# Transformer block: gated conv and recurrent mixer, expert lookup, attention, feed-forward

A Trainium2 kernel in Tile, and a series of changes to it. Each change is traced through the code, then its result is given.

The kernel runs `first` (adaptive norm, input projection, convolutions, recurrence, output projection), `peer` (expert lookup over 128 blocks of experts, dense for 384 tokens and by gathered rows for the other 128) and `second` (attention and feed-forward). Weights arrive by DMA as `raw` tiles and are split into float32r high and low parts, and `mm3` forms each product from three TensorE matmuls in PSUM. `ada_part` and `ada_sum` build the six modulation vectors in `self.ada`, which later stages read as per-partition scalars. Tiles come from pools whose tags rotate over a fixed number of slots. Tile derives every semaphore from the reads and writes, and `after` only adds scheduling edges without a wait.

## The inputs

The reference program's inputs, by name, type and shape:

~~~text
x: float32 [1, 512, 1024]
c: float32 [1, 1024]
w_ada: float32 [1, 1024, 6144]
b_ada: float32 [1, 6144]
norm1_g: float32 [1, 1024]
w_in: float32 [1, 1024, 2560]
conv_a_w: float32 [1, 3, 512]
conv_b_w: float32 [1, 4, 512]
conv_b_b: float32 [1, 512]
w_r: float32 [1, 8, 64, 64]
b_r: float32 [1, 8, 64]
w_i: float32 [1, 8, 64, 64]
b_i: float32 [1, 8, 64]
lru_lambda: float32 [1, 8, 64]
gn_a: float32 [1, 512]
gn_b: float32 [1, 512]
w_out: float32 [1, 1024, 1024]
norm2_g: float32 [1, 1024]
w_q: float32 [1, 1024, 1024]
sub_keys: float32 [1, 8, 2, 128, 64]
expert_u: float32 [1, 16384, 1024]
expert_v: float32 [1, 16384, 1024]
final_g: float32 [1024]
positions_2: int32 [1, 512]
norm_mix_g_2: float32 [1, 1024]
w_in_2: float32 [1, 1024, 4008]
b_forget_2: float32 [1, 8]
q_a_norm_g_2: float32 [1, 256]
w_q_up_2: float32 [1, 256, 768]
kv_a_norm_g_2: float32 [1, 128]
w_kv_up_2: float32 [1, 128, 1024]
w_branch_a_2: float32 [1, 512, 1024]
w_branch_b_2: float32 [1, 512, 1024]
b_gate_2: float32 [1, 2048]
w_out_2: float32 [1, 1024, 1024]
norm_ffn_g_2: float32 [1, 1024]
w_ffn_gate_2: float32 [1, 1024, 2816]
w_ffn_up_2: float32 [1, 1024, 2816]
w_ffn_down_2: float32 [1, 2816, 1024]
norm_final_g_2: float32 [1024]
~~~

## The kernel

This version passes the check below. Parts that the changes do not touch are left out, as marked.

~~~python
from contextlib import ExitStack
import numpy as np
import concourse.bass as bass
import concourse.tile as tile
from concourse import mybir
F32 = mybir.dt.float32
F32R = mybir.dt.float32r
F16 = mybir.dt.float16
I32 = mybir.dt.int32
U32 = mybir.dt.uint32
AF = mybir.ActivationFunctionType
ALU = mybir.AluOpType
AX = mybir.AxisListType
PSUM = bass.MemoryType.PSUM
DRAM = bass.MemoryType.DRAM
P = 128
T = 512
D = 1024
KT = D // P
TD = 384
RING = 22
SP = 66
U_EVERY = 3.5
G_EVERY = 4
W_ACT = 1.0
W_BOTH = 4.3
W_V = 1.9
LAST = 3
NE = 128
TB = 16
NTB = TD // TB
W_IN = (0, 1, 4, 5, 2, 3, 6, 7, 8, 9)
HEADS = {7: (0, 4, 5, 6, 7), 16: (1, 2), 19: (3,)}
GATE_A = (1, 4, 5, 7)
GATE_B = (1, 3, 5, 6)
EPS = 1e-6
NEG = -3.0e38
FF = 2816
FT = FF // P
ROWS = [16 // (a + 1) for a in range(16)]
STARTS = [sum(ROWS[:a]) for a in range(16)]
NCAND = sum(ROWS)
VECS = [("c", 8), ("b_ada", 48), ("norm1", 8), ("norm2", 8), ("final", 8), ("tap_a", 12), ("tap_b", 16),
# ... lines 44 to 46 left out
VOFF = {}
# ... lines 48 to 51 left out
NV = _o
class K:
    def __init__(self, tc, a, ctx):
        self.tc, self.nc, self.a, self.ctx = tc, tc.nc, a, ctx
    def pool(self, name, bufs=1, space=None, ctx=None, side=None):
        kw = {} if space is None else {"space": space}
        if side:
            kw["side"] = side
        if space is not DRAM:
            kw["reuse_waits"] = "tile"
        return (ctx or self.ctx).enter_context(self.tc.tile_pool(name=name, bufs=bufs, **kw))
    def v(self, name, i=0, n=1):
        o, w = VOFF[name]
        return self.vec[:, o + i:o + i + n]
    def after(self, ins, before):
        self.tc.add_manual_dep(ins.ins, before.ins.name, mybir.DependencyInfo(
            mybir.DependencyClass.NoSync, mybir.DependencyReason.SCHED_ONLY), reason="pace")
    def split(self, hi, lo, src, eng=None):
        self.nc.scalar.activation(hi, src, AF.Copy)
        (eng or self.nc.vector).tensor_tensor(lo, src, hi.bitcast(F32), op=ALU.subtract)
    def wload(self, src, cols):
        raw = self.rawp.tile([P, 2048], F32, name="raw")
        self.nc.sync.dma_start(raw[:, :cols], src)
        return raw
    def wsplit(self, raw, pool=None, name=None, bufs=2, eng=None):
        cols = raw.shape[1]
        if pool is None:
            hi = self.whp.tile([P, 1024], F32R, name="whi")
            lo = self.wlp.tile([P, 1024], F32R, name="wlo")
        else:
            hi, lo = [pool.tile([P, cols], F32R, name=name + x, bufs=bufs) for x in "hl"]
        self.split(hi[:, :cols], lo[:, :cols], raw, eng)
        return hi, lo
    def mm3(self, out, trip, start=True, stop=True):
        nc = self.nc
        n = len(trip)
        first = None
        for i, (wh, wl, xh, xl) in enumerate(trip):
            ins = nc.tensor.matmul(out, wh, xh, start=start and i == 0, stop=False)
            first = first or ins
            nc.tensor.matmul(out, wh, xl, start=False, stop=False)
            nc.tensor.matmul(out, wl, xh, start=False, stop=stop and i == n - 1)
        return first
    def proj(self, blocks, kt, xh, xl, fn, psp, nb=256, m=P, tag="mm", ntok=T, behind=(), pre=None, eng=None, order=None):
        n = 0
        xh, xl = [x if isinstance(x, list) else [x[:, k] for k in range(kt)] for x in (xh, xl)]
        for i, src in enumerate(blocks):
            raw = pre if i == 0 and pre is not None else self.wload(src, kt * nb)
            g = max(1, 1024 // nb)
            ws = []
            for k0 in range(0, kt, g):
                kn = min(g, kt - k0)
                h, l = self.wsplit(raw[:, k0 * nb:(k0 + kn) * nb], eng=eng)
                ws += [(h[:, i * nb:(i + 1) * nb], l[:, i * nb:(i + 1) * nb]) for i in range(kn)]
            for j in range(nb // m):
                ps = psp(n) if callable(psp) else psp.tile([P, T], F32, name="mm", tag=tag)
                s = slice(j * m, (j + 1) * m)
                first = self.mm3(ps[:m, :ntok], [(ws[k][0][:, s], ws[k][1][:, s], xh[k][:, :ntok], xl[k][:, :ntok])
                                                 for k in order or range(kt)])
                if n < len(behind):
                    self.after(first, behind[n])
                fn(n, ps)
                n += 1
    def stat(self, st, sq, first, last, tts=range(T // P)):
        nc = self.nc
        for tt in tts:
            ins = nc.tensor.matmul(st[:, tt:tt + 1], sq[:, tt * P:(tt + 1) * P], self.ones[:, :1],
                             start=first and tt == 0, stop=last and tt == tts[-1], skip_group_check=True)
        return ins
    def sumsq(self, st, n, src, acc, sq, eng=None):
        nc = self.nc
        sq = acc if n == 0 else sq
        nc.scalar.activation(sq, src, AF.Square)
        if 0 < n < KT - 1:
            (eng or nc.vector).tensor_tensor(acc, acc, sq, op=ALU.add)
        if n >= KT - 2:
            self.stat(st, acc if n < KT - 1 else sq, n == KT - 2, n == KT - 1)
    def rstd(self, out, st, n):
        nc = self.nc
        nc.vector.tensor_scalar(out, st, 1.0 / n, EPS, op0=ALU.mult, op1=ALU.add)
        nc.vector.reciprocal(out, out)
        nc.scalar.activation(out, out, AF.Sqrt)
    def bcast(self, out, tok, tts=range(T // P)):
        for tt in tts:
            ins = self.nc.tensor.transpose(out[:, tt * P:(tt + 1) * P], tok[:, tt:tt + 1].to_broadcast([P, P]),
                                           self.ident)
        return ins
    def build(self):
# ... lines 140 to 145 left out
        self.vec = cp.tile([P, NV], F32, name="vec")
        nc.sync.dma_start(self.vec, a["vec"])
        self.ones = cp.tile([P, P], F32, name="ones")
        nc.vector.memset(self.ones, 1.0)
        jp = cp.tile([P, P], I32, name="jp")
        nc.gpsimd.iota(jp, pattern=[[1, P]], base=0, channel_multiplier=-1)
        self.ident = cp.tile([P, P], F32, name="ident")
        nc.vector.tensor_scalar(self.ident, jp, 0.0, None, op0=ALU.is_equal)
        self.ada = cp.tile([P, 6, KT], F32, name="ada")
        self.A1 = cp.tile([P, KT], F32, name="A1")
        self.A2 = cp.tile([P, KT], F32, name="A2")
        dp = self.pool("x1d", 1, DRAM)
        self.x1d = dp.tile([P, KT, T], F32, name="x1d")
        self.csd = dp.tile([P, T], F32, name="csd")
        self.resd = dp.tile([P, KT, T], F32, name="resd")
        self.hh = hp.tile([P, KT, T], F32R, name="hh")
        self.hl = hp.tile([P, KT, T], F32R, name="hl")
        self.rt = cp.tile([P, 3, 4], F32, name="rt")
        self.fm = cp.tile([P, KT], F32, name="fm")
        nc.vector.tensor_tensor(self.fm, self.v("final", 0, 8), self.v("nmix", 0, 8), op=ALU.mult)
        self.h2g = cp.tile([P, D], F32, name="h2g")
        self.first()
        self.peer()
        self.second()
    def log1p(self, out, e, s, s2, acc):
        nc = self.nc
        nc.vector.tensor_scalar(acc, e, 2.0, None, op0=ALU.add)
        nc.vector.reciprocal(acc, acc)
        nc.vector.tensor_tensor(s, e, acc, op=ALU.mult)
        nc.vector.tensor_tensor(s2, s, s, op=ALU.mult)
        nc.vector.tensor_scalar(acc, s2, 2.0 / 17, 2.0 / 15, op0=ALU.mult, op1=ALU.add)
        for n in (13, 11, 9, 7, 5, 3, 1):
            nc.vector.tensor_tensor(acc, acc, s2, op=ALU.mult)
            nc.vector.tensor_scalar(acc, acc, 2.0 / n, None, op0=ALU.add)
        nc.vector.tensor_tensor(out, acc, s, op=ALU.mult)
    def first(self):
        nc, tc, a = self.nc, self.tc, self.a
        with ExitStack() as ctx:
            sp = self.pool("f1", 1, ctx=ctx)
            wk = self.pool("f2", 2, ctx=ctx)
            xres = self.pool("x0", 1, None, ctx, "right").tile([P, KT, T], F32, name="xres")
            psp = self.pool("fps", 3, PSUM, ctx)
            pst = self.pool("fst", 1, PSUM, ctx)
            psr = self.pool("fpr", 2, PSUM, ctx)
            hh, hl = self.hh, self.hl
            y = sp.tile([P, 8, T], F32, name="y")
            rg = sp.tile([P, 4, T], F32, name="rg")
            ig = sp.tile([P, 4, T], F32, name="ig")
            th = sp.tile([P, 4, T], F32, name="th")
            def ada_part(part, bufs=None):
                acc = wk.tile([P, D], F32, name="acc", bufs=1) if part else \
                    rg[:, :2].rearrange("p a t -> p (a t)")
                for q in range(4):
                    if bufs is None:
                        raw = (th, rg, ig)[(4 * part + q) % 3]
                    else:
                        raw = bufs[q] if q < len(bufs) else self.rawp.tile([P, 4, T], F32, name="raw")
                    raw = raw.rearrange("p a t -> p (a t)")
                    (nc.gpsimd if bufs is None else nc.sync).dma_start(
                        raw.rearrange("p (k n) -> p k n", k=2), a["w_ada"][part, :, 2 * q:2 * q + 2])
                    for k in range(2):
                        s = raw[:, k * D:(k + 1) * D]
                        sc = cact[:, 2 * q + k:2 * q + k + 1]
                        if bufs is None:
                            nc.scalar.activation(s if q or k else acc, s, AF.Copy, scale=sc)
                            if q or k:
                                nc.gpsimd.tensor_tensor(acc, acc, s, op=ALU.add)
                        elif q or k:
                            self.row = nc.vector.scalar_tensor_tensor(acc, s, sc, acc, op0=ALU.mult, op1=ALU.add)
                        else:
                            nc.vector.tensor_scalar(acc, s, sc, None, op0=ALU.mult)
                return lambda *order: ada_sum(part, acc, *order)
            def ada_sum(part, acc, order=None):
                ps = pst.tile([P, KT], F32, name="adp")
                for j0, j1 in ((0, 2), (2, KT)) if part == 0 else ((0, KT),):
                    for j in range(j0, j1):
                        ins = nc.tensor.matmul(ps[:, j:j + 1], acc[:, j * P:(j + 1) * P], self.ones[:, :1],
                                               start=True, stop=True)
                        if order and j == 0:
                            self.after(ins, order)
                    ins = nc.vector.tensor_tensor(self.ada[:, part, j0:j1], ps[:, j0:j1],
                                                  self.v("b_ada", part * 8 + j0, j1 - j0), op=ALU.add)
                    self.row = self.row if j0 else ins
            cact = sp.tile([P, KT], F32, name="cact")
            nc.scalar.activation(cact, self.v("c", 0, 8), AF.Silu)
            for k in range(0, KT, 4):
                nc.sync.dma_start(xres[:, k:k + 4], a["xT"][:, k:k + 4])
            ada_part(1, [y[:, :4], y[:, 4:], rg, ig])()
            nc.vector.scalar_tensor_tensor(self.A1, self.ada[:, 1], 1.0, self.v("norm1", 0, 8),
                                           op0=ALU.add, op1=ALU.mult)
            st = pst.tile([P, 4], F32, name="st")
            sacc = sp.tile([P, T], F32, name="sacc")
            for k in range(KT):
                self.sumsq(st, k, xres[:, k], sacc, wk.tile([P, T], F32, name="sq"), nc.gpsimd)
            rt = sp.tile([P, 4], F32, name="rt")
            self.rstd(rt, st, D)
            R1 = psr.tile([P, T], F32, name="R", tag="R")
# ... lines 243 to 256 left out
            pre = self.rawp.tile([P, 2048], F32, name="raw")
            first = nc.sync.dma_start(pre, a["w_in"][W_IN[0]])
            nl = sp.tile([P, 8, 4], F32, name="nl")
# ... lines 260 to 270 left out
            wrh = sp.tile([P, 8 * P], F32R, name="wrh")
            wrl = sp.tile([P, 8 * P], F32R, name="wrl")
            self.split(wrh, wrl, wri, nc.gpsimd)
            sel = sp.tile([P, 2], F32, name="sel")
# ... lines 275 to 278 left out
            def conv(out, xp, taps, n, bias=None):
                if bias is None:
                    nc.vector.tensor_scalar(out, xp[:, n - 1:n - 1 + T], taps[:, n - 1:n], None, op0=ALU.mult)
                else:
                    nc.vector.tensor_scalar(out, xp[:, n - 1:n - 1 + T], taps[:, n - 1:n], bias,
                                            op0=ALU.mult, op1=ALU.add)
                for k in range(n - 1):
                    nc.vector.scalar_tensor_tensor(out, xp[:, k:k + T], taps[:, k:k + 1], out,
                                                   op0=ALU.mult, op1=ALU.add)
            def zfn(n, ps):
                if n < 4:
                    xp = wk.tile([P, T + 3], F32, name="xp")
                    nc.vector.memset(xp[:, :3], 0.0)
                    nc.scalar.activation(xp[:, 3:], ps, AF.Copy)
                    xh = wk.tile([P, T], F32, name="xh")
                    conv(xh, xp, self.v("tap_b", 4 * n, 4), 4, self.v("conv_b", n))
                    xhh = wk.tile([P, T], F32R, name="xhh")
                    xhl = wk.tile([P, T], F32R, name="xhl")
                    self.split(xhh, xhl, xh)
                    for g, (dst, b) in enumerate(((rg, "b_r"), (ig, "b_i"))):
                        pr = psr.tile([P, T], F32, name="pr", tag="R")
                        w = slice((g * 4 + n) * P, (g * 4 + n + 1) * P)
                        self.mm3(pr, [(wrh[:, w], wrl[:, w], xhh, xhl)])
                        nc.scalar.activation(dst[:, n], pr, AF.Sigmoid, bias=self.v(b, n))
                    nc.vector.tensor_tensor(ig[:, n], ig[:, n], xh, op=ALU.mult)
                    if n == 3:
                        lru()
                elif n < 8:
                    ge = wk.tile([P, T], F32, name="ge")
                    nc.scalar.activation(ge, ps, AF.Gelu_apprx_tanh)
                    nc.vector.tensor_tensor(y[:, n], y[:, n], ge, op=ALU.mult)
                    if n in HEADS:
                        head_stats(HEADS[n])
                else:
                    c, w = divmod(n - 8, 3)
                    if w == 0:
                        gcs[c] = wk.tile([P, T], F32, name="gc")
                        nc.scalar.activation(gcs[c], ps, AF.Copy)
                    elif w == 1:
                        xp = wk.tile([P, T + 3], F32, name="xp")
                        nc.vector.memset(xp[:, :2], 0.0)
                        nc.vector.tensor_tensor(xp[:, 2:2 + T], gcs[c], ps, op=ALU.mult)
                        cv = wk.tile([P, T], F32, name="cv")
                        conv(cv, xp, self.v("tap_a", 3 * c, 3), 3)
                        gcs[c] = cv
                    else:
                        nc.vector.tensor_tensor(y[:, c], gcs[c], ps, op=ALU.mult)
                        if n in HEADS:
                            head_stats(HEADS[n])
            def lru():
# ... lines 329 to 332 left out
                for c in range(4):
                    a2 = wk.tile([P, T], F32, name="a2")
# ... lines 335 to 341 left out
            def head_stats(cs):
                n = len(cs)
                hs = pst.tile([P, n, 4, 2], F32, name="hs", tag="hs", bufs=1)
                for i, c in enumerate(cs):
                    sq = wk.tile([P, T], F32, name="sq")
                    nc.scalar.activation(sq, y[:, c], AF.Square)
                    for tt in range(4):
                        nc.tensor.matmul(hs[:, i, tt], sq[:, tt * P:(tt + 1) * P], sel, start=True, stop=True)
                r = wk.tile([P, n, 4, 2], F32, name="hr")
                self.rstd(r, hs, 64)
                for i, c in enumerate(cs):
                    rr = wk.tile([P, 4, 2, 64], F32, name="hrr")
                    nc.scalar.activation(rr, r[:, i, :, :, None].to_broadcast([P, 4, 2, 64]), AF.Copy)
                    R = psr.tile([P, T], F32, name="R", tag="R")
                    for tt in range(4):
                        nc.tensor.transpose(R[:, tt * P:(tt + 1) * P], rr[:, tt].rearrange("p h d -> p (h d)"),
                                            self.ident)
                    g = self.v("gn_a", c) if c < 4 else self.v("gn_b", c - 4)
                    nc.vector.scalar_tensor_tensor(y[:, c], y[:, c], g, R, op0=ALU.mult, op1=ALU.mult)
            for i in W_IN:
                self.proj([a["w_in"][i]], KT, hh, hl, lambda n, ps: zfn(2 * i + n, ps), psp,
                          pre=pre if i == W_IN[0] else None,
                          eng=nc.gpsimd if i in W_IN[:2] else None)
                if i == 1:
                    for part in (2, 4, 3):
                        ada_part(part)()
                    part5 = ada_part(5)
            nc.vector.scalar_tensor_tensor(self.A2, self.ada[:, 4], 1.0, self.v("norm2", 0, 8),
                                           op0=ALU.add, op1=ALU.mult)
            for c in range(KT):
                self.split(hh[:, c], hl[:, c], y[:, c])
            st2 = pst.tile([P, 4], F32, name="st2", tag="st")
            def ofn(n, ps):
                nc.vector.scalar_tensor_tensor(xres[:, n], ps, self.ada[:, 2, n:n + 1], xres[:, n],
                                               op0=ALU.mult, op1=ALU.add)
                self.sumsq(st2, n, xres[:, n], sacc, wk.tile([P, T], F32, name="sq"))
            self.proj([a["w_out"][i] for i in range(4)], KT, hh, hl, ofn, psp,
                      order=(4, 5, 6, 7, 0, 1, 2, 3))
            nc.sync.dma_start(self.x1d, xres)
            rt2 = sp.tile([P, 4], F32, name="rt2")
            self.rstd(rt2, st2, D)
            R2 = psr.tile([P, T], F32, name="R", tag="R")
            part5(self.bcast(R2, rt2))
            hg = th[:, :2].rearrange("p a (b t) -> p (a b) t", t=P)
            for k in range(KT):
                t = wk.tile([P, T], F32, name="t")
                nc.vector.scalar_tensor_tensor(t, xres[:, k], self.A2[:, k:k + 1], R2, op0=ALU.mult, op1=ALU.mult)
                b = self.ada[:, 3, k:k + 1]
                nc.scalar.activation(hh[:, k], t, AF.Identity, bias=b)
                nc.vector.scalar_tensor_tensor(hl[:, k], t, b, hh[:, k].bitcast(F32), op0=ALU.add, op1=ALU.subtract)
                if TD < T:
                    nc.vector.tensor_scalar(hg[:, k], t[:, TD:], b, None, op0=ALU.add)
                    if k % 4 == 3:
                        tp = psr.tile([P, T], F32, name="tp", tag="R")
                        for j in range(4):
                            nc.tensor.transpose(tp[:, j * P:(j + 1) * P], hg[:, k - 3 + j], self.ident)
                        nc.scalar.activation(self.h2g[:, (k - 3) * P:(k + 1) * P], tp, AF.Copy)
    def topk(self, tile_i, sc, tkp, consts, res):
        nc = self.nc
        stc, wtc, btc = consts
        s1 = tkp.tile([P, 16, 16], F32, name="s1")
        ix = tkp.tile([P, 16, 16], U32, name="ix")
# ... lines 404 to 418 left out
        cand = tkp.tile([P, 8, NCAND], F32, name="cand")
# ... lines 420 to 427 left out
        bv = tkp.tile([P, 8, 16], F32, name="bv")
        bp = tkp.tile([P, 8, 16], U32, name="bp")
# ... lines 430 to 441 left out
        e = tkp.tile([P, 16, 8], F32, name="e")
# ... lines 443 to 445 left out
        sm = tkp.tile([P, 8], F32, name="sm")
# ... lines 447 to 450 left out
        pos = tkp.tile([P, 16, 8], F16, name="pos")
        nc.vector.tensor_copy(pos, bp.rearrange("p h k -> p k h"))
        ij = tkp.tile([P, 2, 16, 8], F16, name="ij")
        nc.vector.tensor_copy(ij, ix.rearrange("p (h c) r -> p c r h", c=2))
        di = tkp.tile([P, 16, 8], F16, name="di")
# ... lines 456 to 459 left out
        ge = tkp.tile([P, 16, P], F16, name="ge")
        nc.vector.tensor_tensor(ge, pf[:, None, :].to_broadcast([P, 16, P]), stc, op=ALU.is_ge)
        m = tkp.tile([P, 16, P], F16, name="m")
        def tree(out):
            for n in (8, 4, 2):
                nc.vector.tensor_tensor(m[:, :n], m[:, :n], m[:, n:2 * n], op=ALU.add)
            nc.vector.tensor_tensor(out, m[:, 0], m[:, 1], op=ALU.add)
        def by_head(x):
            return x[:, :, None, :].to_broadcast([P, 16, 16, 8])
# ... lines 469 to 474 left out
        bb = tkp.tile([P, P], F16, name="bb")
# ... lines 476 to 483 left out
    def peer(self):
        nc, tc, a = self.nc, self.tc, self.a
        hh, hl = self.hh, self.hl
        NT = TD // P
        with ExitStack() as ctx:
            gd = self.pool("gdram", 1, DRAM, ctx)
            gdram = gd.tile([NTB, P, P, TB], F32, name="gdram")
# ... lines 491 to 496 left out
            def u_step(e, eng=None):
                if e % 2 == 0:
                    uraw[0] = self.wload(a["uT"][e // 2], 2048)
                z = (e % 2) * D
                hi, lo = (w.rearrange("p (k n) -> p k n", k=KT) for w in self.wsplit(uraw[0][:, z:z + D], eng=eng))
                ps = pact.tile([P, TD], F32, name="act")
                self.mm3(ps, [(hi[:, k], lo[:, k], hh[:, k, :TD], hl[:, k, :TD]) for k in range(KT)])
                if e < SP:
                    r = pers.tile([P, TD], F32, name="sp", bufs=2)
                    nc.scalar.activation(r, ps, AF.Gelu)
                    nc.sync.dma_start(actd[e], r)
                else:
                    r = rp.tile([P, TD], F32, name="ring", bufs=RING)
                    nc.scalar.activation(r, ps, AF.Gelu)
                    ring[e] = r
            def act(e):
                if e >= SP:
                    return ring.pop(e)
                r = pers.tile([P, TD], F32, name="sp", bufs=2)
                nc.sync.dma_start(r, actd[e])
                return r
            gres = {n: pers.tile([P, P], F32, name="gr" + n) for n in "ijg"}
            gidx = pers.tile([P, P], I32, name="gidx")
            dots = pers.tile([P, P], F32, name="dots")
            grp = self.pool("grow", 3, ctx=ctx)
            coef = [None]
            acc = [None]
            def behind(ins):
                if coef[0] is not None:
                    self.after(ins, coef[0])
            def gather(n, k):
                row = grp.tile([P, D], F32, name="row")
                nc.gpsimd.indirect_dma_start(out=row, out_offset=None, in_=a[n],
                                             in_offset=bass.IndirectOffsetOnAxis(ap=gidx[:, k:k + 1], axis=0))
                return row
            def gsteps():
                for k in range(P):
                    row = gather("eu", k)
                    behind(nc.vector.scalar_tensor_tensor(row, row, 1.0, self.h2g, op0=ALU.mult, op1=ALU.mult,
                                                          accum_out=dots[:, k:k + 1]))
                    yield
                nc.scalar.activation(dots, dots, AF.Gelu)
                nc.vector.tensor_tensor(dots, dots, gres["g"], op=ALU.mult)
                for k in range(P):
                    row = gather("ev", k)
                    if k == 0:
                        nc.vector.tensor_scalar(acc[0], row, dots[:, k:k + 1], None, op0=ALU.mult)
                    else:
                        behind(nc.vector.scalar_tensor_tensor(acc[0], row, dots[:, k:k + 1], acc[0], op0=ALU.mult,
# ... lines 546 to 548 left out
            actd = gd.tile([max(SP, 1), P, TD], F32, name="actd")
            scd = gd.tile([T // P, P, 16 * P], F32, name="scd")
            with ExitStack() as pctx:
# ... lines 552 to 554 left out
                kh = kp.tile([P, 8, 256], F32R, name="kh")
                kl = kp.tile([P, 8, 256], F32R, name="kl")
                raw = self.wload(a["keys"], 2048)
                self.split(kh.rearrange("p a b -> p (a b)"), kl.rearrange("p a b -> p (a b)"), raw)
                qh = kp.tile([P, 8, T], F32R, name="qh")
                ql = kp.tile([P, 8, T], F32R, name="ql")
                def qfn(n, ps):
                    self.split(qh[:, n], ql[:, n], ps)
                self.proj([a["w_q"][i] for i in range(4)], KT, hh, hl, qfn, pps, tag="pps")
                tr = stp.tile([P, 4, T], F32, name="tr", tag="scst")
# ... lines 565 to 567 left out
                hpi = kp.tile([P, 1], F32, name="hpi")
# ... lines 569 to 571 left out
                for tt in reversed(range(T // P)):
                    s = slice(tt * P, (tt + 1) * P)
                    sc = stp.tile([P, 16 * P], F32, name="scst")
                    for hp in range(4):
                        ps = pps.tile([P, T], F32, name="scp", tag="pps")
# ... lines 577 to 582 left out
            with ExitStack() as pctx:
# ... lines 584 to 589 left out
                stc = kp.tile([P, 16, P], F16, name="stc")
                wtc = kp.tile([P, 16, P], F16, name="wtc")
                btc = kp.tile([P, 16, P], F16, name="btc")
# ... lines 593 to 596 left out
                io32 = kp.tile([P, P], I32, name="io32")
                nc.gpsimd.iota(io32, pattern=[[1, P]], base=0, channel_multiplier=0)
                iota4 = kp.tile([P, P, 4], F16, name="iota4")
                nc.vector.tensor_copy(iota4, io32[:, :, None].to_broadcast([P, P, 4]))
                def scores(tt):
                    sc = scp.tile([P, 16, P], F32, name="sc")
                    nc.sync.dma_start(sc.rearrange("p a b -> p (a b)"), scd[tt])
                    return sc
                def gates(tt, res):
                    pt = pps.tile([P, 3, P], F32, name="pt", tag="pps")
                    for n, x in enumerate("ijg"):
                        nc.tensor.transpose(pt[:, n], res[x], self.ident)
                    it = tkp.tile([P, 2, P], F16, name="it", bufs=2)
                    nc.vector.tensor_copy(it, pt[:, :2])
                    gs = tkp.tile([P, P], F32, name="gs", bufs=2)
                    nc.vector.tensor_scalar(gs, pt[:, 2], 2048.0, None, op0=ALU.mult)
                    gt = tkp.tile([P, 2, P], F16, name="gt", bufs=2)
# ... lines 614 to 616 left out
                    for b in range(P // TB):
                        stage = ohp.tile([P, P, TB], F32, name="stage")
                        for half in range(2):
                            t0 = b * TB + half * 8
                            def bc(x):
                                return x[:, t0:t0 + 8].rearrange("p (g t) -> p g t", t=4)[:, :, None, :] \
                                    .to_broadcast([P, 2, P, 4])
                            io = iota4[:, None].to_broadcast([P, 2, P, 4])
                            oj, oi, oa = [ohp.tile([P, 2, P, 4], F16, name=x) for x in ("oj", "oi", "oa")]
# ... lines 626 to 629 left out
                            for q in range(2):
                                ps = pgs.tile([P, 4, P], F32, name="pg")
# ... lines 632 to 639 left out
                def chain():
# ... lines 641 to 643 left out
                    for n, tt in enumerate(order):
                        res = gres if tt == NT else {n: tkp.tile([P, P], F32, name="tr" + n, bufs=2) for n in "ijg"}
# ... lines 646 to 650 left out
                        else:
                            gf = tkp.tile([P, P], F32, name="gf")
# ... lines 653 to 658 left out
                for cost in chain():
                    due += cost
                    if self.early >= 0:
                        owed += cost
                        while owed > G_EVERY and self.early < P:
                            owed -= G_EVERY
                            next(gs)
                            self.early += 1
                    while due > U_EVERY and todo:
                        due -= U_EVERY
                        u_step(todo.pop(0), nc.gpsimd)
                for e in todo:
                    u_step(e, nc.gpsimd)
            epi = self.pool("epi", 1, ctx=ctx)
            vp = self.pool("vp", 2, ctx=ctx)
            pout = self.pool("pout", 1, PSUM, ctx)
            outs = [[pout.tile([P, 512], F32, name=f"po{tt}{d}") for tt in range(NT)] for d in range(2)]
            vraw = {}
            G = {}
            late = []
            def v_step(e):
# ... lines 680 to 682 left out
                if e % 8 == 0:
                    G[0] = vp.tile([P, NTB, 8, TB], F32, name="G")
                    nc.sync.dma_start(G[0], gdram[:, :, e:e + 8, :].rearrange("b j i t -> j b i t"))
                c = vp.tile([P, TD], F32, name="cf")
                coef[0] = nc.vector.tensor_tensor(c.rearrange("p (b t) -> p b t", t=TB),
                                                  act(e).rearrange("p (b t) -> p b t", t=TB),
                                                  G[0][:, :, e % 8, :], op=ALU.mult)
                ch = vp.tile([P, TD], F32R, name="ch", bufs=LAST)
                cl = vp.tile([P, TD], F32R, name="cl", bufs=LAST)
                self.split(ch, cl, c)
                vh, vl = self.wsplit(vraw[0][:, z:z + D])
                def half(d):
                    w = slice(d * 512, (d + 1) * 512)
                    for tt in range(NT):
                        s = slice(tt * P, (tt + 1) * P)
                        self.mm3(outs[d][tt], [(ch[:, s], cl[:, s], vh[:, w], vl[:, w])],
                                 start=e == 0, stop=e == NE - 1)
# ... lines 700 to 702 left out
                else:
                    late.append(half)
            acc[0] = epi.tile([P, D], F32, name="acc")
            total = SP * W_ACT + (NE - RING - SP) * W_BOTH + RING * W_V
            at, done = 0.0, self.early
            left = 2 * P - done
            for e in range(NE):
# ... lines 710 to 713 left out
                while done < self.early + left * at / total:
                    next(gs, None)
                    done += 1
            for _ in gs:
                pass
            rctx.close()
            self.x2 = x2 = {}
            ot = []
            def evac(d):
                ot.clear()
                for tt in range(NT):
                    o = epi.tile([P, 512], F32, name="ot", bufs=2 * NT)
                    self.evac = nc.scalar.activation(o, outs[d][tt], AF.Copy)
                    ot.append(o)
                if TD < T:
                    ot.append(acc[0][:, d * 512:(d + 1) * 512])
            def turn(k):
                x1 = x2[k] = epi.tile([P, T], F32, name="x1", bufs=6)
                nc.sync.dma_start(x1, self.x1d[:, k])
                tp = pact.tile([P, T], F32, name="tpo", tag="act")
                for tt in range(T // P):
                    nc.tensor.transpose(tp[:, tt * P:(tt + 1) * P], ot[tt][:, (k % 4) * P:(k % 4 + 1) * P],
                                        self.ident)
                nc.vector.scalar_tensor_tensor(x2[k], tp, self.ada[:, 5, k:k + 1], x1,
                                               op0=ALU.mult, op1=ALU.add)
                fm = self.fm[:, k:k + 1]
                nc.scalar.activation(hh[:, k], x2[k], AF.Copy, scale=fm)
                nc.vector.scalar_tensor_tensor(hl[:, k], x2[k], fm, hh[:, k].bitcast(F32),
                                               op0=ALU.mult, op1=ALU.subtract)
                nc.sync.dma_start(self.resd[:, k], x2[k])
            evac(0)
            todo = list(range(4))
            for n, half in enumerate(late):
                half(1)
                while todo and len(todo) > 4 - 4 * (n + 1) // (LAST - 1):
# ... lines 749 to 776 left out
    def attend(self, q, k, v, nq, scale, bias, out, row, pools):
# ... lines 778 to 780 left out
        for qt in range(nq):
            n = (qt + 1) * P
            s = slice(qt * P, n)
            S = pss.tile([P, T], F32, name="S")
# ... lines 785 to 787 left out
            lg = wk.tile([P, T], F32, name="lg", bufs=5)
            sm = wk.tile([P, 4], F32, name="sm", bufs=5)
# ... lines 790 to 796 left out
            pt = pst.tile([P, 4, P], F32, name="pt", tag="pt")
# ... lines 798 to 800 left out
        o = psv.tile([P, T], F32, name="o", tag="o")
# ... lines 802 to 808 left out
    def second(self):
        nc, tc, a = self.nc, self.tc, self.a
        hh, hl, x2 = self.hh, self.hl, self.x2
        NQ = T // P
        dr = self.pool("sdram", 1, DRAM)
        n8d = dr.tile([8, T], F32, name="n8d")
        gated = dr.tile([16, P, T], F32, name="gated")
        up = self.pool("sU", 1, None, None, "right")
        with ExitStack() as octx:
# ... lines 818 to 825 left out
            def unit(tag):
                return up.tile([P, 4, T], F32, name="u" + tag, tag=tag)
            def bank(n):
                pool, tag = ((pss, "S"), (psm, "mm"), (pss, "S"), (psg, "g"), (pst, "pt"), (pst, "pt"))[n % 6]
                return pool.tile([P, T], F32, name="mm", tag=tag)
            cs = op.tile([P, T], F32, name="cs")
            nc.sync.dma_start(cs, self.csd)
            E = op.tile([P, 96], F32, name="E")
            nc.vector.tensor_copy(E, self.ident[:, :96])
            nc.vector.tensor_copy(E[96:, 64:96], self.ident[96:, 96:])
            mA = op.tile([P, T], F32, name="mA")
            mB = op.tile([P, T], F32, name="mB")
# ... lines 838 to 853 left out
            st = psx.tile([P, 2, NQ], F32, name="st", tag="x")
# ... lines 855 to 864 left out
            Rr = op.tile([P, T], F32, name="Rr")
            Rp = psx.tile([P, T], F32, name="Rp", tag="x")
# ... lines 867 to 870 left out
            cqn = [op.tile([P, 2, T], F32R, name=f"cqn{i}") for i in range(2)]
            ckn = [op.tile([P, T], F32R, name=f"ckn{i}") for i in range(2)]
            ks = [[op.tile([P, T], F32R, name=f"k{i}{n}") for i in range(2)] for n in range(2)]
            c8, n8 = ub[:8, 2], ub[:8, 3]
            cT = op.tile([P, NQ, 8], F32, name="cT")
            yf = op.tile([P, 4, T], F32, name="yf")
            def rope(t, ps):
                nc.vector.tensor_tensor(t, cs, ps, op=ALU.mult)
                o = psx.tile([P, T], F32, name="ro", tag="x")
                nc.tensor.matmul(o[:96], E, t, start=True, stop=True)
                return o
            cqs = []
            def norm(tiles, g, n, dst):
                st = psv.tile([P, 4], F32, name="stn", tag="o")
# ... lines 885 to 888 left out
                r = wk.tile([P, 4], F32, name="nr")
                self.rstd(r, st, n)
                R = psv.tile([P, T], F32, name="Rn", tag="o")
# ... lines 892 to 896 left out
            def forget(sp):
                z = ua[:8, 3]
                nc.vector.tensor_scalar(z, sp[:8], self.v("b_forget")[:8], None, op0=ALU.add)
                p = psx.tile([P, NQ, 8], F32, name="zT", tag="x")
# ... lines 901 to 908 left out
                p = psx.tile([P, T], F32, name="lf", tag="x")
# ... lines 910 to 915 left out
                p = psx.tile([P, NQ, 8], F32, name="cTp", tag="x")
# ... lines 917 to 939 left out
            def gate_tiles():
                def fn(n, ps):
                    t = wk.tile([P, T], F32, name="gt", tag="t3", bufs=3)
                    nc.vector.tensor_tensor(t, Rr, ps, op=ALU.mult)
                    nc.sync.dma_start(gated[gi[0]], t)
                    gi[0] += 1
                for i in range(8):
                    self.proj([a["w_in2"][8 + i]], KT, hh, hl, fn, psg, tag="g", behind=self.anchor)
                    yield
# ... lines 949 to 959 left out
            def qk(dst, scale):
                def fn(n, ps):
                    t = wk.tile([P, T], F32, name="qt", tag="t3", bufs=3)
                    nc.vector.scalar_tensor_tensor(t, ps, scale, Rr, op0=ALU.mult, op1=ALU.mult)
                    self.split(dst[n][0], dst[n][1], t)
                return fn
            def va_proj(blk):
# ... lines 967 to 971 left out
                for tt in range(NQ):
# ... lines 973 to 975 left out
                    t = wk.tile([P, 256], F32, name="vt", tag="t3", bufs=3)
                    nc.vector.tensor_scalar(t, ps[:, :256], rt[:, 2, tt:tt + 1], None, op0=ALU.mult)
                    self.split(va[blk][0][:, tt], va[blk][1][:, tt], t)
            for half in range(2):
# ... lines 980 to 986 left out
                for h in range(4 * half, 4 * half + 4):
                    pr, row = h // 2, 64 * (h % 2)
                    pq = pr - 2 * half
                    if h == 0:
                        nb = psx.tile([P, T], F32, name="nb", tag="x")
                        nc.tensor.matmul(nb, self.ident[:8, h:h + 1].to_broadcast([8, P]), n8, start=True, stop=True)
                    else:
                        nb = wk.tile([P, T], F32, name="nb")
                        nc.sync.dma_start(nb, n8d[h:h + 1].to_broadcast([P, T]))
                    def bias(qt, b):
                        n = (qt + 1) * P
                        nc.vector.scalar_tensor_tensor(b[:, :n], nb[:, :n], cT[:, qt, h:h + 1], mA[:, T - n:],
                                                       op0=ALU.add, op1=ALU.add)
                        return b[:, :n]
# ... lines 1001 to 1019 left out
            for tt in range(NQ):
                s = slice(tt * P, (tt + 1) * P)
                ps = psm.tile([P, T], F32, name="mm")
                self.mm3(ps, [(ckn[0][:, s], ckn[1][:, s], h[:, :512], l[:, :512])])
                self.split(vb[0][:, tt], vb[1][:, tt], ps)
            for hd in range(8):
# ... lines 1026 to 1028 left out
                ps = psm.tile([P, T], F32, name="mm")
# ... lines 1030 to 1036 left out
                ps = psm.tile([P, T], F32, name="mm")
# ... lines 1038 to 1078 left out
        Rp = psv.tile([P, T], F32, name="xR", tag="o")
        self.bcast(Rp, self.rt[:, 0])
        nc.scalar.activation(Rx, Rp, AF.Copy)
        st = psx.tile([P, 4], F32, name="fst", tag="x")
        def ofn(n, ps):
            r = ur[:, n % 2]
            nc.sync.dma_start(r, self.resd[:, n])
            nc.vector.scalar_tensor_tensor(r, r, self.v("final", n), Rx, op0=ALU.mult, op1=ALU.mult)
            nc.vector.tensor_tensor(hm[n], r, ps, op=ALU.add)
            self.sumsq(st, n, hm[n], us[:, 2], us[:, n % 2])
            g = self.v("nffn", n)
            nc.scalar.activation(hh[:, n], hm[n], AF.Copy, scale=g)
            nc.vector.scalar_tensor_tensor(hl[:, n], hm[n], g, hh[:, n].bitcast(F32),
                                           op0=ALU.mult, op1=ALU.subtract)
# ... lines 1093 to 1095 left out
        rt = tp.tile([P, 4], F32, name="frt")
        self.rstd(rt, st, D)
        Rp = psv.tile([P, T], F32, name="fR", tag="o")
        self.bcast(Rp, rt)
        Rf = tp.tile([P, T], F32, name="Rf")
        nc.scalar.activation(Rf, Rp, AF.Copy)
        slots = [u[:, i].bitcast(F32R) for u in [unit(x) for x in ("ph", "pl", "0", "1", "2", "3")] for i in range(4)]
        slots += [tp.tile([P, T], F32R, name=f"ah{i}") for i in range(2 * FT - len(slots))]
        ah = [slots[::2], slots[1::2]]
        sil = [None, None]
        def gfn(n, ps):
            t = wk.tile([P, T], F32, name="ft", bufs=3)
            nc.vector.tensor_tensor(t, Rf, ps, op=ALU.mult)
            if n % 2 == 0:
                sil[1] = nc.scalar.activation(t, t, AF.Silu)
                sil[0] = t
            else:
                nc.vector.tensor_tensor(t, t, sil[0], op=ALU.mult)
                self.split(ah[0][n // 2], ah[1][n // 2], t)
        self.proj([a["w_gu"][i] for i in range(FT)], KT, hh, hl, gfn, bank)
        st3 = psx.tile([P, 4], F32, name="ost", tag="x")
        sacc = tp.tile([P, T], F32, name="sacc")
        rt3 = tp.tile([P, 4], F32, name="ort")
        wd = [tp.tile([P, 3 * P], F32R, name=f"wd{i}") for i in range(2)]
        self.after(nc.scalar.activation(rt3, self.ones[:, :4], AF.Sqrt), sil[1])
        def down(ps, w, half, k0, k1, s):
            h, l = w
            return self.mm3(ps[:, s], [(h[:, (k - k0) * P:(k - k0 + 1) * P], l[:, (k - k0) * P:(k - k0 + 1) * P],
                                 ah[0][half * 11 + k][:, s], ah[1][half * 11 + k][:, s]) for k in range(k0, k1)],
                     start=half == 0 and k0 == 0, stop=half == 1 and k0 == 8)
        def groups(n, own=None):
            for half in range(2):
                raw = self.wload(a["w_dn"][n, half], 1408)
                for k0, k1 in ((0, 8), (8, 11)):
                    w = own if own and half and k0 else None
                    if w:
                        self.split(w[0], w[1], raw[:, k0 * P:k1 * P])
                    yield w or self.wsplit(raw[:, k0 * P:k1 * P]), half, k0, k1
        for n in range(KT - 1):
# ... lines 1135 to 1138 left out
            self.sumsq(st3, n, hm[n], sacc, wk.tile([P, T], F32, name="sq"))
        n = KT - 1
        sq = wk.tile([P, T], F32, name="sq")
        hs = [slice(0, T // 2), slice(T // 2, T)]
        pss2 = [bank(n + i) for i in range(2)]
        def finish(i):
            s, tts = hs[i], range(2 * i, 2 * i + 2)
            nc.vector.tensor_tensor(hm[n][:, s], hm[n][:, s], pss2[i][:, s], op=ALU.add)
            nc.scalar.activation(sq[:, s], hm[n][:, s], AF.Square)
            marks.append(self.stat(st3, sq, False, True, tts))
            self.rstd(rt3[:, 2 * i:2 * i + 2], st3[:, 2 * i:2 * i + 2], D)
            R3 = psv.tile([P, T], F32, name="oR", tag="o")
            marks.append(self.bcast(R3, rt3, tts))
            return R3
        def scale(i, R3):
            s = hs[i]
            for k in range(KT):
                nc.vector.scalar_tensor_tensor(hm[k][:, s], hm[k][:, s], self.v("nfin", k), R3[:, s],
                                               op0=ALU.mult, op1=ALU.mult)
                if k % 2:
                    nc.sync.dma_start(a["out"][k - 1:k + 1, :, s].rearrange("k p t -> p k t"),
                                      uv[k // 4][:, k % 4 - 1:k % 4 + 1, s])
        gs = list(groups(n, wd))
        marks = []
        for i in range(2):
# ... lines 1164 to 1167 left out
            scale(i, finish(i))
def _blocks(w, nb):
    k, n = w.shape
    return np.ascontiguousarray(w.reshape(k // P, P, n // nb, nb).transpose(2, 1, 0, 3)).reshape(n // nb, P, -1)
def _cols(v):
    return np.asarray(v).reshape(-1, P).T
INV_FREQ = [1.0, 0.5623413324356079, 0.3162277638912201, 0.17782793939113617, 0.10000000149011612,
# ... lines 1175 to 1177 left out
def layout(i):
# ... lines 1179 to 1183 left out
    def put(name, m):
        c, w = VOFF[name]
        vec[:m.shape[0], c:c + w] = m
# ... lines 1187 to 1206 left out
    put("invf", np.tile(np.asarray(INV_FREQ, f), 8)[:, None])
# ... lines 1208 to 1251 left out
def kernel(**inputs):
# ... lines 1253 to 1256 left out
    aps = {n: nc.dram_tensor(f"in_{n}_dram", x.shape, mybir.dt.from_np(x.dtype), kind="ExternalInput").ap()
           for n, x in arrays.items()}
    aps["out"] = nc.dram_tensor("out_0_dram", (KT, P, T), F32, kind="ExternalOutput").ap()
# ... lines 1260 to 1266 left out
~~~

## The check

Each version is built for the chip and then run in the instruction-level simulator with its race detector on. The run must end, and the outputs must be finite and agree with the reference within bounds. A version can fail by a data race (a PSUM bank conflict among them), a semaphore race, a deadlock, NaN or inf, wrong values, a read of memory that it has not written, or a refusal by the build. The simulator fills memory that was never written with NaN and refuses most reads of bytes that still belong to an earlier tile. Tile gives a tile its slot at its first write; tiles of one tag take their slots in the order in which the code first writes them, while other ready work may be reordered; a deadlock over slots is found when the kernel is built.

## Change 1, to the kernel above

~~~diff
--- before.py
+++ after.py
@@ -381,7 +381,7 @@
             rt2 = sp.tile([P, 4], F32, name="rt2")
             self.rstd(rt2, st2, D)
             R2 = psr.tile([P, T], F32, name="R", tag="R")
-            part5(self.bcast(R2, rt2))
+            self.bcast(R2, rt2)
             hg = th[:, :2].rearrange("p a (b t) -> p (a b) t", t=P)
             for k in range(KT):
                 t = wk.tile([P, T], F32, name="t")
~~~

The change stops calling `part5` after the `bcast` of `rt2` into `R2`, so the closure that `ada_part(5)` returned is kept but never run. Two things are to be checked: whether `self.ada[:, 5]` is still written before `turn` reads it, and whether the scaling loop over `k` gets a complete `R2` from the bare `bcast` call.

`ada_part(5)` is called in the `i == 1` pass of the `W_IN` loop. It loads `a["w_ada"]` and sums eight scaled rows into `acc`, then returns `lambda *order: ada_sum(part, acc, *order)`. The write to `self.ada[:, part, j0:j1]` stands inside `ada_sum`, so it happens only when that closure is called. Parts 2, 4 and 3 call it at once through `ada_part(part)()`. For part 5 the call was the edited line: `part5` is a local name of `first`, and all lines of `first` after its assignment are printed. The eight columns of `self.ada[:, 5]` therefore stay unwritten.

`bcast` runs four transposes, one per `tt`, each filling 128 of the 512 columns of `R2`. Its return value only served as a scheduling mark. Tile makes the vector reads of `R2` wait for all four, so this place holds.

Each `turn(k)` passes `self.ada[:, 5, k:k + 1]` as the scalar of the `scalar_tensor_tensor` that makes `x2[k]`. That read takes bytes of `ada` that were never written.

Verdict: it reads memory that it has not written, or goes out of bounds.

Result: the version read memory that it had not written, or went out of bounds.

~~~text
RuntimeError: Attempt to read data for sbuf tensor ada_78 (id: 10) accessed memory that's uninitialized
~~~

## Change 2, to the kernel above

~~~diff
--- before.py
+++ after.py
@@ -519,6 +519,7 @@
             gidx = pers.tile([P, P], I32, name="gidx")
             dots = pers.tile([P, P], F32, name="dots")
             grp = self.pool("grow", 3, ctx=ctx)
+            more = []
             coef = [None]
             acc = [None]
             def behind(ins):
@@ -670,6 +671,7 @@
                 for e in todo:
                     u_step(e, nc.gpsimd)
             epi = self.pool("epi", 1, ctx=ctx)
+            more.append(self.pool("grow2", 6, ctx=ctx))
             vp = self.pool("vp", 2, ctx=ctx)
             pout = self.pool("pout", 1, PSUM, ctx)
             outs = [[pout.tile([P, 512], F32, name=f"po{tt}{d}") for tt in range(NT)] for d in range(2)]
@@ -717,18 +719,25 @@
             for _ in gs:
                 pass
             rctx.close()
+            halves = []
+            def place():
+                if not halves:
+                    row = more[0].tile([P, D], F32, name="row")
+                    halves.extend((row[:, :512], row[:, 512:]))
+                return halves.pop(0)
+            ots = [[place() for tt in range(NT)] for d in range(2)]
             self.x2 = x2 = {}
             ot = []
             def evac(d):
                 ot.clear()
                 for tt in range(NT):
-                    o = epi.tile([P, 512], F32, name="ot", bufs=2 * NT)
+                    o = ots[d][tt]
                     self.evac = nc.scalar.activation(o, outs[d][tt], AF.Copy)
                     ot.append(o)
                 if TD < T:
                     ot.append(acc[0][:, d * 512:(d + 1) * 512])
             def turn(k):
-                x1 = x2[k] = epi.tile([P, T], F32, name="x1", bufs=6)
+                x1 = x2[k] = place()
                 nc.sync.dma_start(x1, self.x1d[:, k])
                 tp = pact.tile([P, T], F32, name="tpo", tag="act")
                 for tt in range(T // P):
~~~

The change opens a six-slot pool `grow2` and takes the `ot` and `x1` tiles as 512-column halves of its rows through `place`, instead of from `epi`. Two things are to be checked: whether every row beyond the sixth gets a slot whose earlier halves have had their last read, and whether the order in which `evac` and `turn` first write the rows leaves no wait cycle.

`place` hands out columns `:512` and `512:` of a `[P, D]` row, so one row serves two requests. `ots` takes 2 × 3 halves, since `NT` is 384 / 128 = 3: rows 1 to 3. `turn` takes one half for each of `KT` = 8 values of `k`: rows 4 to 7. With six slots, only the row of `k` = 6 and 7 must wait for a slot. Row 1 holds `ots[0][0]` and `ots[0][1]`, written by `evac(0)` and transposed by `turn(0)` to `turn(3)`. Those transposes need `ot`, `self.ident` and a `tpo` bank, and nothing of row 7. Tile holds the DMA into row 7 until a row is released.

First writes go to rows 1 and 2, then 4 and 5, then 3, 6 and 7, because a `turn` with `k` of 4 or more reads the `ot` filled from `ots[1]`. Row 3 is created early but takes its slot only when written. The first six rows written find a free slot, and the seventh waits on earlier work, so no circle forms.

`epi` gives up 6 × 2 KiB twice, and `grow2` takes 6 × 4 KiB: 24 KiB each.

Verdict: it passes the check.

Result: the version passed the check.

## Change 3, to the kernel above

This one passes the check and is taken as given; later changes start from it.

~~~diff
--- before.py
+++ after.py
@@ -33,6 +33,7 @@
 HEADS = {7: (0, 4, 5, 6, 7), 16: (1, 2), 19: (3,)}
 GATE_A = (1, 4, 5, 7)
 GATE_B = (1, 3, 5, 6)
+ADA_IN = {2: (2, 2), 3: (2, 2), 6: (2, 1), 7: (2, 1), 8: (2, 0)}
 EPS = 1e-6
 NEG = -3.0e38
 FF = 2816
@@ -92,8 +93,9 @@
             nc.tensor.matmul(out, wh, xl, start=False, stop=False)
             nc.tensor.matmul(out, wl, xh, start=False, stop=stop and i == n - 1)
         return first
-    def proj(self, blocks, kt, xh, xl, fn, psp, nb=256, m=P, tag="mm", ntok=T, behind=(), pre=None, eng=None, order=None):
+    def proj(self, blocks, kt, xh, xl, fn, psp, nb=256, m=P, tag="mm", ntok=T, behind=(), pre=None, eng=None, order=None, last=0):
         n = 0
+        order = order or range(kt)
         xh, xl = [x if isinstance(x, list) else [x[:, k] for k in range(kt)] for x in (xh, xl)]
         for i, src in enumerate(blocks):
             raw = pre if i == 0 and pre is not None else self.wload(src, kt * nb)
@@ -219,10 +221,8 @@
                 ps = pst.tile([P, KT], F32, name="adp")
                 for j0, j1 in ((0, 2), (2, KT)) if part == 0 else ((0, KT),):
                     for j in range(j0, j1):
-                        ins = nc.tensor.matmul(ps[:, j:j + 1], acc[:, j * P:(j + 1) * P], self.ones[:, :1],
-                                               start=True, stop=True)
-                        if order and j == 0:
-                            self.after(ins, order)
+                        nc.tensor.matmul(ps[:, j:j + 1], acc[:, j * P:(j + 1) * P], self.ones[:, :1],
+                                         start=True, stop=True)
                     ins = nc.vector.tensor_tensor(self.ada[:, part, j0:j1], ps[:, j0:j1],
                                                   self.v("b_ada", part * 8 + j0, j1 - j0), op=ALU.add)
                     self.row = self.row if j0 else ins
~~~

## Change 4, on top of change 3

~~~diff
--- before.py
+++ after.py
@@ -105,14 +105,24 @@
                 kn = min(g, kt - k0)
                 h, l = self.wsplit(raw[:, k0 * nb:(k0 + kn) * nb], eng=eng)
                 ws += [(h[:, i * nb:(i + 1) * nb], l[:, i * nb:(i + 1) * nb]) for i in range(kn)]
+            pss = [None] * (nb // m)
+            n0 = n
+            def part(j, ks):
+                s = slice(j * m, (j + 1) * m)
+                if ks[0] == order[0]:
+                    pss[j] = psp(n0 + j) if callable(psp) else psp.tile([P, T], F32, name="mm", tag=tag)
+                first = self.mm3(pss[j][:m, :ntok],
+                                 [(ws[k][0][:, s], ws[k][1][:, s], xh[k][:, :ntok], xl[k][:, :ntok]) for k in ks],
+                                 start=ks[0] == order[0], stop=ks[-1] == order[-1])
+                if ks[0] == order[0] and n0 + j < len(behind):
+                    self.after(first, behind[n0 + j])
+            cut = kt - last if last and i == 0 else 0
+            if cut:
+                for j in range(nb // m):
+                    part(j, order[:cut])
             for j in range(nb // m):
-                ps = psp(n) if callable(psp) else psp.tile([P, T], F32, name="mm", tag=tag)
-                s = slice(j * m, (j + 1) * m)
-                first = self.mm3(ps[:m, :ntok], [(ws[k][0][:, s], ws[k][1][:, s], xh[k][:, :ntok], xl[k][:, :ntok])
-                                                 for k in order or range(kt)])
-                if n < len(behind):
-                    self.after(first, behind[n])
-                fn(n, ps)
+                part(j, order[cut:])
+                fn(n, pss[j])
                 n += 1
     def stat(self, st, sq, first, last, tts=range(T // P)):
         nc = self.nc
@@ -194,30 +204,34 @@
             rg = sp.tile([P, 4, T], F32, name="rg")
             ig = sp.tile([P, 4, T], F32, name="ig")
             th = sp.tile([P, 4, T], F32, name="th")
-            def ada_part(part, bufs=None):
+            def ada_row(acc, s, k):
+                sc = cact[:, k:k + 1]
+                if k:
+                    self.row = nc.vector.scalar_tensor_tensor(acc, s, sc, acc, op0=ALU.mult, op1=ALU.add)
+                else:
+                    nc.vector.tensor_scalar(acc, s, sc, None, op0=ALU.mult)
+            def ada_part(part, bufs):
                 acc = wk.tile([P, D], F32, name="acc", bufs=1) if part else \
                     rg[:, :2].rearrange("p a t -> p (a t)")
                 for q in range(4):
-                    if bufs is None:
-                        raw = (th, rg, ig)[(4 * part + q) % 3]
-                    else:
-                        raw = bufs[q] if q < len(bufs) else self.rawp.tile([P, 4, T], F32, name="raw")
+                    raw = bufs[q] if q < len(bufs) else self.rawp.tile([P, 4, T], F32, name="raw")
                     raw = raw.rearrange("p a t -> p (a t)")
-                    (nc.gpsimd if bufs is None else nc.sync).dma_start(
-                        raw.rearrange("p (k n) -> p k n", k=2), a["w_ada"][part, :, 2 * q:2 * q + 2])
+                    nc.sync.dma_start(raw.rearrange("p (k n) -> p k n", k=2), a["w_ada"][part, :, 2 * q:2 * q + 2])
                     for k in range(2):
-                        s = raw[:, k * D:(k + 1) * D]
-                        sc = cact[:, 2 * q + k:2 * q + k + 1]
-                        if bufs is None:
-                            nc.scalar.activation(s if q or k else acc, s, AF.Copy, scale=sc)
-                            if q or k:
-                                nc.gpsimd.tensor_tensor(acc, acc, s, op=ALU.add)
-                        elif q or k:
-                            self.row = nc.vector.scalar_tensor_tensor(acc, s, sc, acc, op0=ALU.mult, op1=ALU.add)
-                        else:
-                            nc.vector.tensor_scalar(acc, s, sc, None, op0=ALU.mult)
-                return lambda *order: ada_sum(part, acc, *order)
-            def ada_sum(part, acc, order=None):
+                        ada_row(acc, raw[:, k * D:(k + 1) * D], 2 * q + k)
+                return lambda: ada_sum(part, acc)
+            def ada_rest():
+                bufs = [x[:, 2 * i:2 * i + 2].rearrange("p a t -> p (a t)") for x in (th, rg) for i in range(2)]
+                for n, part in enumerate((2, 4, 3, 5)):
+                    i = 2 * (n % 2)
+                    acc = ig[:, i:i + 2].rearrange("p a t -> p (a t)")
+                    for k in range(KT):
+                        nc.gpsimd.dma_start(bufs[k % 4], a["w_ada"][part, :, k])
+                        ada_row(acc, bufs[k % 4], k)
+                        if k == KT - 1:
+                            ada_sum(part, acc)
+                        yield
+            def ada_sum(part, acc):
                 ps = pst.tile([P, KT], F32, name="adp")
                 for j0, j1 in ((0, 2), (2, KT)) if part == 0 else ((0, KT),):
                     for j in range(j0, j1):
@@ -358,14 +372,16 @@
                                             self.ident)
                     g = self.v("gn_a", c) if c < 4 else self.v("gn_b", c - 4)
                     nc.vector.scalar_tensor_tensor(y[:, c], y[:, c], g, R, op0=ALU.mult, op1=ALU.mult)
+            rest = ada_rest()
+            def ada_steps(n):
+                for _ in range(n):
+                    next(rest, None)
             for i in W_IN:
-                self.proj([a["w_in"][i]], KT, hh, hl, lambda n, ps: zfn(2 * i + n, ps), psp,
-                          pre=pre if i == W_IN[0] else None,
+                def fn(n, ps):
+                    zfn(2 * i + n, ps)
+                    ada_steps(ADA_IN.get(i, (0, 0))[n])
+                self.proj([a["w_in"][i]], KT, hh, hl, fn, psp, pre=pre if i == W_IN[0] else None,
                           eng=nc.gpsimd if i in W_IN[:2] else None)
-                if i == 1:
-                    for part in (2, 4, 3):
-                        ada_part(part)()
-                    part5 = ada_part(5)
             nc.vector.scalar_tensor_tensor(self.A2, self.ada[:, 4], 1.0, self.v("norm2", 0, 8),
                                            op0=ALU.add, op1=ALU.mult)
             for c in range(KT):
@@ -381,7 +397,7 @@
             rt2 = sp.tile([P, 4], F32, name="rt2")
             self.rstd(rt2, st2, D)
             R2 = psr.tile([P, T], F32, name="R", tag="R")
-            part5(self.bcast(R2, rt2))
+            self.bcast(R2, rt2)
             hg = th[:, :2].rearrange("p a (b t) -> p (a b) t", t=P)
             for k in range(KT):
                 t = wk.tile([P, T], F32, name="t")
~~~

The change splits the `proj` matmuls into `part` calls and replaces the later `ada_part` calls and `part5` with a generator, `ada_rest`, stepped from the input projection. Two things are to be checked: whether the steps counted in `ADA_IN` carry `ada_rest` through `ada_sum` for every part read later, and whether `th`, `rg` and `ig` hold nothing still needed when `ada_rest` overwrites them.

`ada_rest` yields once per `k`, so its parts 2, 4, 3 and 5 need 4 × 8 = 32 steps, and `ada_sum` runs in each part's eighth. `fn` steps it by `ADA_IN.get(i, (0, 0))[n]`: 4 steps at `i` = 2, 4 at 3, 3 at 6, 3 at 7 and 2 at 8, in all 16. Step 8 reaches `ada_sum` for part 2, and step 16 reaches it for part 4, in time for `self.A2`. The generator is then left suspended, with parts 3 and 5 not begun.

`rg` and `ig` receive the gates for `n` below 4, at `i` = 0 and 1, and `lru()` is called at `n == 3`. The first step comes at `i` = 2, later in the code, so Tile holds the overwriting DMAs behind those reads. `hg` takes `th` afterwards. This place holds.

The loop over `k` then passes `b = self.ada[:, 3, k:k + 1]` as the bias of the activation into `hh[:, k]`: a read of `ada` never written. `turn` would read `self.ada[:, 5]` likewise, but its data descend from this `hh`, so part 3 is met first.

Verdict: it reads memory that it has not written, or goes out of bounds.

Result: the version read memory that it had not written, or went out of bounds.

~~~text
RuntimeError: Attempt to read data for sbuf tensor ada_78 (id: 10) accessed memory that's uninitialized
~~~
